# A change to a kernel

A Trainium2 kernel in Tile for eight cores. Each change is traced through the code before it is run; then its result is given, and at the end why.

## The inputs

From the reference program:

~~~python
D_MODEL = 2048
BATCH = 1
SEQ = 512
DEPTH = 1
HEAD_DIM = 64
A_HEADS = 16
A_KV_HEADS = 2
WINDOW = 128
BLOCK = 128
B_HEADS = 16
KV_RANK = 256
IDX_HEADS = 16
IDX_DIM = 64
TOPK_MAX = 256
NUM_BUCKETS = 32
MAX_DISTANCE = 128
D_FF = 5632
CONV_WIDTH = 3
EPS = 1e-6
NEG_INF = -1e30
IDX_SCALE = IDX_DIM ** -0.5 * IDX_HEADS ** -0.5
MIX_WIDTH = (A_HEADS + B_HEADS) * HEAD_DIM
A_Q = A_HEADS * HEAD_DIM
A_KV = A_KV_HEADS * HEAD_DIM
B_Q = B_HEADS * HEAD_DIM
I_Q = IDX_HEADS * IDX_DIM
IN_WIDTH = A_Q + 2 * A_KV + B_Q + KV_RANK + I_Q + IDX_DIM + IDX_HEADS
SPLIT_POINTS = (
    A_Q,
    A_Q + A_KV,
    A_Q + 2 * A_KV,
    A_Q + 2 * A_KV + B_Q,
    A_Q + 2 * A_KV + B_Q + KV_RANK,
    A_Q + 2 * A_KV + B_Q + KV_RANK + I_Q,
    A_Q + 2 * A_KV + B_Q + KV_RANK + I_Q + IDX_DIM,
)
kernel_name = "hymba_swa_dsa_convffn_adaln"
_drawn_inputs = setup_float32
def setup_float32(seed: int = 0) -> dict:
    key = jax.random.key(0)
    ks = jax.random.split(key, 20)
    f32 = jnp.float32
    nrm = lambda k, shape, s: jax.random.normal(k, shape, f32) * s
    return {
        "x": nrm(ks[0], (BATCH, SEQ, D_MODEL), 1.0),
        "c": nrm(ks[1], (BATCH, D_MODEL), 1.0),
        "w_mod": nrm(ks[2], (DEPTH, D_MODEL, 6 * D_MODEL), D_MODEL ** -0.5),
        "b_mod": nrm(ks[3], (DEPTH, 6 * D_MODEL), 0.02),
        "norm_attn": 1.0 + nrm(ks[4], (DEPTH, D_MODEL), 0.02),
        "w_in": nrm(ks[5], (DEPTH, D_MODEL, IN_WIDTH), D_MODEL ** -0.5),
        "attn_sinks": nrm(ks[6], (DEPTH, A_HEADS), 0.5),
        "kv_norm": 1.0 + nrm(ks[7], (DEPTH, KV_RANK), 0.02),
        "w_uk": nrm(ks[8], (DEPTH, B_HEADS, KV_RANK, HEAD_DIM), KV_RANK ** -0.5),
        "w_uv": nrm(ks[9], (DEPTH, B_HEADS, KV_RANK, HEAD_DIM), KV_RANK ** -0.5),
        "rel_bias": nrm(ks[10], (NUM_BUCKETS, A_HEADS + B_HEADS), 0.3),
        "w_out": nrm(ks[11], (DEPTH, MIX_WIDTH, D_MODEL), MIX_WIDTH ** -0.5),
        "norm_ffn": 1.0 + nrm(ks[12], (DEPTH, D_MODEL), 0.02),
        "w_up": nrm(ks[13], (DEPTH, D_MODEL, 2 * D_FF), D_MODEL ** -0.5),
        "conv_w": nrm(ks[14], (DEPTH, CONV_WIDTH, D_FF), CONV_WIDTH ** -0.5),
        "conv_b": nrm(ks[15], (DEPTH, D_FF), 0.02),
        "w_down": nrm(ks[16], (DEPTH, D_FF, D_MODEL), D_FF ** -0.5),
        "norm_final": 1.0 + nrm(ks[17], (D_MODEL,), 0.02),
    }
def setup_float32(seed=0):
    import zlib
    import numpy as np
    out = dict(_drawn_inputs(seed))
    spreads = {}
    factors = {'norm_attn': 5.738,
     'attn_sinks': 38.955,
     'kv_norm': 8.0,
     'norm_ffn': 4.123,
     'conv_b': 6.907,
     'norm_final': 8.224}
    for name, (base, spread) in spreads.items():
        noise = np.random.default_rng([zlib.crc32(name.encode()), seed]).standard_normal(out[name].shape)
        drawn = base * np.exp(spread * noise) if base else spread * noise
        out[name] = __import__('jax').numpy.asarray(drawn.astype(out[name].dtype))
    for name, factor in factors.items():
        out[name] = (out[name] * factor).astype(out[name].dtype)
    return out
def setup_inputs():
    return {k: jnp.asarray(v).astype(jnp.bfloat16) for k, v in setup_float32(0).items()}
~~~

## The kernel

This version passes the check below. Parts that the changes do not touch are left out, as marked.

~~~python
import math
import numpy as np
import ml_dtypes
import concourse.bass as bass
from concourse import mybir
F32 = mybir.dt.float32
F32R = mybir.dt.float32r
BF = mybir.dt.bfloat16
OP = mybir.AluOpType
AF = mybir.ActivationFunctionType
AX = mybir.AxisListType
G8 = [list(range(8))]
NEG = -1e30
NBF = ml_dtypes.bfloat16
# ... lines 15 to 22 left out
def kernel(tc, ins, outs):
    nc = tc.nc
    pe, act, dve, pool_e, sync = nc.tensor, nc.scalar, nc.vector, nc.gpsimd, nc.sync
    pid = nc.sync.partition_id()
# ... lines 27 to 51 left out
    c_oneh = nc.inline_tensor(oneh.astype(NBF), name="c_oneh")
    c_aug = nc.inline_tensor(aug.astype(NBF), name="c_aug")
    c_cm = nc.inline_tensor(cm.astype(NBF), name="c_cm")
    gscr = nc.dram_tensor("gscr", [4, 640], BF)
    w_mod, w_in = ins["w_mod"][0], ins["w_in"][0]
    x_d = ins["x"][0]
    win_v = w_in.rearrange("(k p) c -> p k c", p=128)
    wmod_v = w_mod.rearrange("(k p) c -> p k c", p=128)
    Pc = tc.sbuf_pool(name="persist", bufs=1)
    P = Pc.__enter__()
    PSc = tc.psum_pool(name="ps", bufs=1)
    PS = PSc.__enter__()
    I32 = mybir.dt.int32
    def rsqrt_ops(v, w, tag, put):
# ... lines 66 to 71 left out
        put(lambda: dve.tensor_scalar(out=yy.bitcast(I32), in0=tt.bitcast(I32), scalar1=-1, scalar2=0x5F3759DF, op0=OP.mult, op1=OP.add))
        put(lambda: dve.tensor_scalar(out=hh_, in0=v, scalar1=-0.5, scalar2=None, op0=OP.mult))
        for it in range(3):
            put(lambda: dve.tensor_tensor(out=tt, in0=yy, in1=yy, op=OP.mult))
            put(lambda: dve.tensor_tensor(out=tt, in0=tt, in1=hh_, op=OP.mult))
            put(lambda it=it: dve.scalar_tensor_tensor(out=(v if it == 2 else yy), in0=tt, scalar=1.5, in1=yy, op0=OP.add, op1=OP.mult))
    def rsqrt(v, w, tag):
        rsqrt_ops(v, w, tag, lambda f: f())
    def psA(name, shape=(128, 512), dt=F32):
        return PS.tile(list(shape), dt, name=name, tag="A", bufs=4)
    def psB(name, shape=(128, 512), dt=F32):
        return PS.tile(list(shape), dt, name=name, tag="B", bufs=2)
    def psX(name, shape=(128, 512), dt=F32):
        return PS.tile(list(shape), dt, name=name, tag="X", bufs=2)
# ... lines 86 to 99 left out
    rel = P.tile([34, 4], BF, name="rel")
    xown = P.tile([128, 4, 256], BF, name="xown")
    bst = P.tile([128, 4, 512], BF, name="bst")
    rst = P.tile([128, 4], F32, name="rst")
# ... lines 104 to 106 left out
    wt = P.tile([128, 16], F32, name="wt")
# ... lines 108 to 111 left out
    thr = P.tile([128, 1], F32, name="thr")
    snk = P.tile([128, 2], F32, name="snk")
    mid_c = tc.sbuf_pool(name="mid", bufs=1)
    M = mid_c.__enter__()
    kia = M.tile([128, 8, 2, 64], BF, name="kia")
    qr = M.tile([128, 2, 8, 64], BF, name="qr")
    cka = M.tile([128, 8, 2, 64], F32R, name="cka")
    mka = M.tile([128, 8, 256], BF, name="mka")
# ... lines 120 to 126 stand in the diff
    wqi = E.tile([128, 16, 128], BF, name="wqi")
    wkw = E.tile([128, 16, 80], BF, name="wkw")
    qih = E.tile([128, 16, 128], BF, name="qih")
    qil = E.tile([128, 16, 128], BF, name="qil")
    kwh = E.tile([128, 16, 80], BF, name="kwh")
    kwl = E.tile([128, 16, 80], BF, name="kwl")
    gj = E.tile([128, 128], F32, name="gj")
    wms = [E.tile([128, 16, 256], BF, name="wm%d" % s_) for s_ in range(2)]
    xT = E.tile([128, 16, 512], BF, name="xT")
    xTr = E.tile([128, 16, 512], F32R, name="xTr")
    xo = E.tile([128, 16, 2, 64], BF, name="xo")
    xor_ = E.tile([128, 16, 64], F32R, name="xor_")
# ... lines 139 to 145 stand in the diff
    qs = E.tile([128, 2, 8, 64], BF, name="qs")
    kf = E.tile([128, 64], F32, name="kf")
    S = E.tile([128, 256], F32, name="S")
    cand = E.tile([128, 128], F32, name="cand")
# ... lines 150 to 156 stand in the diff
    def seg_load(dst, s_):
        sync.dma_start(out=dst, in_=wmod_v[:, :, bass.ds(pid * 256 + s_ * 2048, 256)])
    def gate(dst, src):
        pool_e.tensor_copy(out=dst, in_=src)
    def matvec(wt_, s_):
        mp = psX("mp", (128, 2, 2))
        for q in range(2):
            for k in range(16):
                pe.matmul(mp[:, q, :], lhsT=wt_[:, k, q * 128:(q + 1) * 128], rhs=csl[:, k, :], start=(k == 0), stop=(k == 15))
        tmp = P.tile([128, 2], F32, name="mvt%d" % s_)
        dve.tensor_tensor(out=tmp[:], in0=mp[:, :, 0], in1=vec1[:, s_ * 2:2 + s_ * 2], op=OP.add)
        dve.tensor_tensor(out=mod[:, s_ * 2:s_ * 2 + 2], in0=tmp[:], in1=mp[:, :, 1], op=OP.add)
    def biascol(raw, lo_, n_, name, dup=False, scale=1.0):
        mp = psX("bp", (128, 2))
        for d in range(2 if dup else 1):
            for k in range(16):
                pe.matmul(mp[d * 64:d * 64 + n_, :], lhsT=raw[:, k, lo_:lo_ + n_], rhs=shl[:, k, :], start=(k == 0), stop=(k == 15))
        t0 = P.tile([128, 1], F32, name=name + "0")
        t = P.tile([128, 1], F32, name=name)
        act.activation(out=t0[:], in_=mp[:, 0:1], func=AF.Copy, scale=scale)
        act.activation(out=t[:], in_=mp[:, 1:2], func=AF.Identity, scale=scale, bias=t0[:])
        return t
    def biasrow(raw, lo_, n_, name):
        mp = psX("br", (2, n_))
        for k in range(16):
            pe.matmul(mp[:], lhsT=shl[:, k, :], rhs=raw[:, k, lo_:lo_ + n_], start=(k == 0), stop=(k == 15))
        t0 = P.tile([2, n_], F32, name=name + "0")
        act.copy(out=t0[:], in_=mp[:])
        mb = psX("brb", (128, n_))
        pe.matmul(mb[:], lhsT=onesf[0:2, :], rhs=t0[:], start=True, stop=True)
        t = P.tile([128, n_], F32, name=name)
        act.copy(out=t[:], in_=mb[:])
        return t
    def rowbc(col, name, ntile, w):
        bp_ = psX("rb", (128, ntile * w))
        dg = E.tile([128, ntile, w], F32, name=name + "d", tag="rbd%d" % ntile, bufs=1)
        for n in range(ntile):
            dve.tensor_scalar(out=dg[0:w, n, :], in0=identf[0:w, 0:w], scalar1=col[0:w, n:n + 1], scalar2=None, op0=OP.mult)
        for n in range(ntile):
            pe.matmul(bp_[:, n * w:(n + 1) * w], lhsT=onesf[0:w, :], rhs=dg[0:w, n, :], start=True, stop=True)
        t = E.tile([128, ntile * w], F32, name=name, tag="rbt%d" % ntile, bufs=1)
        act.copy(out=t[:], in_=bp_[:])
        return t
    def wftile(name, dt=F32R):
        return E.tile([128, 16, 128], dt, name=name, tag="wf", bufs=3)
    sched = tc.manual_schedule()
    sched.__enter__()
    act.dma_start(out=cst[:], in_=ins["c"][0].rearrange("(k p) -> k p", p=128))
    act.dma_start(out=cb[:], in_=c_bf[:, :])
    act.dma_start(out=stg1[12:28, :], in_=ins["norm_attn"][0].rearrange("(k p) -> k p", p=128))
    act.dma_start(out=stg1[30:32, :], in_=ins["kv_norm"][0].rearrange("(q p) -> q p", p=128))
    act.dma_start(out=stg1[0:12, :], in_=ins["b_mod"][0].rearrange("(s q p) -> s q p", s=6, p=128)[:, bass.ds(pida * 2, 2), :])
    act.dma_start(out=stg1[28:30, :], in_=ins["norm_ffn"][0].rearrange("(q p) -> q p", p=128)[bass.ds(pida * 2, 2), :])
    act.dma_start(out=wqi[:], in_=win_v[:, :, bass.ds(pida * 128 + 2560, 128)])
# ... lines 211 to 215 left out
    cp = psB("cp", (128, 16), BF)
# ... lines 217 to 222 left out
    warm = psA("warm")
# ... lines 224 to 226 left out
    vp1 = psB("vp1", (128, 32), BF)
    vec1 = P.tile([128, 32], F32, name="vec1")
    mp1 = psX("mp", (128, 2, 2))
    mp0 = psX("mp", (128, 2, 2))
# ... lines 231 to 236 left out
    for s_, mp_ in ((1, mp1), (0, mp0)):
        tmp = P.tile([128, 2], F32, name="mvt%d" % s_)
        dve.tensor_tensor(out=tmp[:], in0=mp_[:, :, 0], in1=vec1[:, s_ * 2:2 + s_ * 2], op=OP.add)
        dve.tensor_tensor(out=mod[:, s_ * 2:s_ * 2 + 2], in0=tmp[:], in1=mp_[:, :, 1], op=OP.add)
# ... lines 241 to 243 left out
    with tc.collective(replica_groups=G8, shared_outs=[m1a[:]], sems=1) as cc:
        inc = cc.remote_dma_broadcast_einops(m1a[:], m1s[:], remote_sem=cc.sems[0], repeat="R p f -> S p R f")
        cc.wait_inc(cc.sems[0], inc, acquire=[m1a[:]])
    def x_load(q):
        sync.dma_start(out=xs[:, :, q * 512:(q + 1) * 512], in_=x_v[:, :, q * 512:(q + 1) * 512])
    gate(wkw[0:1, 0, 0:1], m1s[0:1, 0:1])
    x_load(0)
    sync.dma_start(out=wkw[:], in_=win_v[:, :, 3584:3664])
# ... lines 252 to 254 left out
    sync.dma_start(out=cmask[:], in_=c_cm[bass.ds(pid, 1), :, :].rearrange("c p f -> (c p) f"))
    sync.dma_start(out=wka[:], in_=win_v[:, :, bass.ds(kvh * 64 + 1024, 64)])
    sync.dma_start(out=wva[:], in_=win_v[:, :, bass.ds(kvh * 64 + 1152, 64)])
    for rt in range(2):
        sync.dma_start(out=wuk[:, rt], in_=ins["w_uk"][0].rearrange("h (rt p) d -> rt p h d", p=128)[rt][:, bass.ds(pid * 2, 2), :])
        sync.dma_start(out=wuv[:, rt], in_=ins["w_uv"][0].rearrange("h (rt p) d -> rt p h d", p=128)[rt][:, bass.ds(pid * 2, 2), :])
    sync.dma_start(out=sinkb[:], in_=ins["attn_sinks"][0:1, bass.ds(pid * 2, 2)].to_broadcast([128, 2]))
    av = P.tile([128, 16], F32, name="av")
    shl = P.tile([128, 16, 2], BF, name="shl")
    avb = av[:].unsqueeze(2)
    dve.scalar_tensor_tensor(out=av[:].rearrange("p (r m) -> p r m", m=2), in0=m1a[:, :, 2:4], scalar=1.0, in1=vec1[:, 12:28].rearrange("p (r m) -> p r m", m=2), op0=OP.add, op1=OP.mult)
# ... lines 266 to 268 left out
    qif, kwf = wftile("qif", F32), wftile("kwf", F32)
    halves = [slice(0, 8), slice(8, 16)]
    for ks in halves:
        dve.tensor_tensor(out=qif[:, ks, :], in0=wqi[:, ks, :], in1=avb[:, ks].to_broadcast([128, 8, 128]), op=OP.mult)
        act.copy(out=qih[:, ks, :], in_=qif[:, ks, :])
# ... lines 274 to 276 left out
    bqi = biascol(wqi, 0, 128, "bqi")
    def xT_block(q):
        for h_ in range(2):
            xp = psA("xp", (128, 2, 512), BF)
# ... lines 281 to 285 left out
            if h_ == 0:
                act.copy(out=xT[:, ks, :], in_=xp[:])
            else:
                dve.tensor_copy(out=xT[:, ks, :], in_=xp[:])
        ks = slice(q * 4, q * 4 + 4)
        for d in range(2):
            v = xT[:, ks, :].rearrange("p k (n t) -> p k n t", n=4)[:, :, :, bass.ds(pidp * 16, 16)]
            pool_e.tensor_copy(out=xo[:, ks, d, :].rearrange("p k (n i) -> p k n i", n=4), in_=v)
    qip = psA("qip")
    def qi_block(q):
        for k in range(q * 4, q * 4 + 4):
            pe.matmul(qip[:], lhsT=qih[:, k, :], rhs=xT[:, k, :], start=(k == 0), stop=False)
            pe.matmul(qip[:], lhsT=qil[:, k, :], rhs=xT[:, k, :], start=False, stop=(k == 15))
    def x_sq(q, n, on_act):
        xi = xs[:, n, q * 512:(q + 1) * 512]
        if on_act:
            act.activation(out=junk_a, in_=xi, func=AF.Square, accum_out=ssqp[:, n, q:q + 1])
        else:
            dve.scalar_tensor_tensor(out=junk_d, in0=xi, scalar=1.0, in1=xi, op0=OP.mult, op1=OP.mult, accum_out=ssqp[:, n, q:q + 1])
    xT_block(0)
    for ks in halves:
        pool_e.tensor_tensor(out=kwf[:, ks, 0:80], in0=wkw[:, ks, :], in1=avb[:, ks].to_broadcast([128, 8, 80]), op=OP.mult)
    for n in range(4):
        x_sq(0, n, n < 2)
    bki = biascol(wkw, 0, 64, "bki", dup=True)
    xT_block(1)
    qi_block(0)
    for ks in halves:
        act.copy(out=kwh[:, ks, :], in_=kwf[:, ks, 0:80])
        pool_e.tensor_tensor(out=kwl[:, ks, :], in0=kwf[:, ks, 0:80], in1=kwh[:, ks, :], op=OP.subtract)
# ... lines 316 to 324 left out
        x_sq(3, n, n < 2)
    gr = psB("gr", (128, 128))
    for k in range(16):
        l = xo[:, k].rearrange("p d t -> p (d t)")
        pe.matmul(gr[:], lhsT=l, rhs=l, start=(k == 0), stop=(k == 15))
    qi_block(3)
    pool_e.tensor_tensor(out=wvs[:], in0=wva[:], in1=avb.to_broadcast([128, 16, 64]), op=OP.mult)
    wq3 = M.tile([128, 8192], BF, name="wq3", tag="oga", bufs=1)
# ... lines 333 to 341 stand in the diff
    dve.tensor_reduce(out=st5[:, 0:4], in_=ssqp[:], axis=AX.X, op=OP.add)
    dve.tensor_copy(out=st5[:, 4:5], in_=stdo[:])
    dve.tensor_scalar(out=st5[:], in0=st5[:], scalar1=1.0 / 2048, scalar2=1e-6, op0=OP.mult, op1=OP.add)
    dve.tensor_copy(out=rs5[:], in_=st5[:])
    rsqrt(rs5[:], 5, "x")
# ... lines 347 to 356 stand in the diff
    qf = E.tile([128, 512], F32, name="qf", tag="pj", bufs=1)
    dve.scalar_tensor_tensor(out=qf[:], in0=stdB[:], scalar=bqi[:], in1=qip[:], op0=OP.mult, op1=OP.add)
# ... lines 359 to 364 stand in the diff
            for d in range(2):
                pe.matmul(kip[d * 64:(d + 1) * 64, :], lhsT=w_[:, k, 0:64], rhs=xo[:, k, 0, :], start=(k == 0 and w_ is kwh), stop=(k == 15 and w_ is kwl))
    dve.tensor_tensor(out=kf[:], in0=kip[:], in1=rBo[:], op=OP.mult)
    dve.tensor_scalar(out=kf[:], in0=kf[:], scalar1=bki[:], scalar2=None, op0=OP.add)
    dve.tensor_copy(out=kis[:, 0, :], in_=kf[:])
    dve.tensor_tensor(out=kis[:, 1, :], in0=kf[:], in1=kis[:, 0, :], op=OP.subtract)
    dve.tensor_tensor(out=qsv[:, 1], in0=qfv, in1=qsv[:, 0], op=OP.subtract)
    with tc.collective(replica_groups=G8, shared_outs=[qr[:], kia[:]], sems=2) as cc:
        inc2 = cc.remote_dma_broadcast_einops(kia[:], kis[:], remote_sem=cc.sems[1], repeat="R p b t -> S p R b t")
# ... lines 374 to 394 stand in the diff
    sync.dma_start(out=bst[:], in_=src)
    sync.dma_start(out=xown[:], in_=x_v[:, :, bass.ds(pid * 256, 256)])
    sync.dma_start(out=nfin[:], in_=ins["norm_final"][bass.ds(pid * 256, 256)].unsqueeze(0).to_broadcast([128, 256]))
    for w in range(3):
        sync.dma_start(out=stg[w * 6:w * 6 + 5, :], in_=ins["conv_w"][0][w, bass.ds(pid * 704, 640)].rearrange("(j p) -> j p", p=128))
# ... lines 400 to 412 stand in the diff
        pool_e.tensor_tensor(out=wcf[rt][:], in0=wckv[:, :, rt * 128:(rt + 1) * 128], in1=avb.to_broadcast([128, 16, 128]), op=OP.mult)
    wc_scale(0)
# ... lines 415 to 421 stand in the diff
        for r2 in range(2):
            R = rp * 2 + r2
            for ti, (qx, kx) in enumerate(((0, 0), (1, 0), (0, 1))):
                for g in range(2):
                    for j in range(2):
# ... lines 427 to 442 stand in the diff
        act.copy(out=t1[:], in_=pp[:])
        pool_e.tensor_tensor(out=t2[:], in0=t1[:], in1=rstB[:], op=OP.mult)
        o = M.tile([128, 512], F32R, name=name, tag=name, bufs=1)
        act.activation(out=o[:], in_=t2[:], func=AF.Identity, bias=b_[:], scale=scale)
        return o
    sel = {"r": 0}
    fill = []
    def fillers(n_):
        for _ in range(min(n_, len(fill))):
            fill.pop(0)()
    def select(n_, per=0):
        for r in range(sel["r"], sel["r"] + n_):
            cur = S if r == 0 else wk
            dve.max(out=cand[:, r * 8:(r + 1) * 8], in_=cur[:])
            fillers(per)
            if r < 15:
# ... lines 459 to 483 stand in the diff
        sps = [psA("sA%d" % j, (128, 256)) for j in range(2)]
        for j in range(2):
            o = sps[j][:, 0:nk]
            pe.matmul(o, lhsT=qaT[j * 64:(j + 1) * 64, n * 128:(n + 1) * 128], rhs=kaT[j * 64:(j + 1) * 64, kb0 * 128:kb0 * 128 + nk], start=True, stop=False)
            pe.matmul(o, lhsT=rident, rhs=bst[:, j, 512 - nk:512], start=False, stop=True)
        sw[n] = dict(sps=sps, kb0=kb0, nk=nk)
    def swa_max(n):
        d = sw[n]
        sps, nk = d["sps"], d["nk"]
        d["nm"] = nm = P.tile([128, 2], F32, name="nmA", tag="nmA", bufs=4)
        for j in range(2):
            dve.tensor_reduce(out=nm[:, j:j + 1], in_=sps[j][:, 0:nk], axis=AX.X, op=OP.max)
    def swa_soft(n):
        d = sw[n]
        sps, nk, nm = d["sps"], d["nk"], d["nm"]
        den, es = [P.tile([128, 2], F32, name=x + "A", tag=x + "A", bufs=4) for x in ("den", "es")]
        for j in range(2):
            pool_e.tensor_scalar(out=nm[:, j:j + 1], in0=nm[:, j:j + 1], scalar1=snk[:, j:j + 1], scalar2=-1.0, op0=OP.max, op1=OP.mult)
        pr = M.tile([128, 2, 256], BF, name="prA", tag="prA", bufs=2)
        for j in range(2):
            act.activation(out=pr[:, j, 0:nk], in_=sps[j][:, 0:nk], func=AF.Exp, bias=nm[:, j:j + 1], accum_out=den[:, j:j + 1])
        for j in range(2):
            act.activation(out=es[:, j:j + 1], in_=snk[:, j:j + 1], func=AF.Exp, bias=nm[:, j:j + 1])
        pool_e.tensor_tensor(out=den[:], in0=den[:], in1=es[:], op=OP.add)
        pool_e.tensor_tensor(out=den[:], in0=den[:], in1=mone[:], op=OP.pow)
        for j in range(2):
            pool_e.tensor_scalar(out=pr[:, j, 0:nk], in0=pr[:, j, 0:nk], scalar1=den[:, j:j + 1], scalar2=None, op0=OP.mult)
        d["pr"] = pr
    oap = psB("oap")
    def swa_pv(n):
        d = sw[n]
        pr, kb0, nb = d["pr"], d["kb0"], d["nk"] // 128
        tpp = psB("tpA", (128, 2, 2, 128), BF)
        for j in range(2):
            for b in range(nb):
                pe.transpose(tpp[:, j, b, :], pr[:, j, b * 128:(b + 1) * 128], ident)
        pt = M.tile([128, 2, 2, 128], BF, name="ptA", tag="ptA", bufs=2)
        act.copy(out=pt[:, :, 0:nb, :], in_=tpp[:, :, 0:nb, :])
# ... lines 522 to 542 stand in the diff
        fill.append(lambda rt=rt: dve.scalar_tensor_tensor(out=kcs[:, rt, :], in0=ckf[:, rt, :], scalar=vec1[:, 30 + rt:31 + rt], in1=crs[:], op0=OP.mult, op1=OP.mult))
    swa_max(0)
    select(1, 1)
# ... lines 546 to 570 stand in the diff
    dve.tensor_reduce(out=thr[:], in_=mx, axis=AX.X, op=OP.min)
# ... lines 572 to 582 stand in the diff
    late_c = tc.sbuf_pool(name="late", bufs=1, reuse_waits="tile")
    L = late_c.__enter__()
    wus = [L.tile([128, 8, 1408], BF, name="wu0")]
    actl = L.tile([128, 2, 8, 512], BF, name="actl")
    wo = L.tile([128, 16, 256], BF, name="wo")
    wus.append(L.tile([128, 8, 1408], BF, name="wu1"))
    wd = L.tile([128, 6, 8, 256], BF, name="wd")
    h2t = L.tile([128, 8256], BF, name="h2t")
    h2a = h2t[:, 0:8192].rearrange("p (m r t) -> p m r t", m=2, r=8)
    wup_v = ins["w_up"][0].rearrange("(r m p) c -> p m r c", m=2, p=128)
    wdn_v = ins["w_down"][0].rearrange("(r f) c -> r f c", r=8)
    def wu_load(m_, h_):
        w = wus[m_]
        if h_ == 0:
            sync.dma_start(out=w[:, :, 0:704], in_=wup_v[:, m_, :, bass.ds(pid * 704, 704)])
            sync.dma_start(out=w[:, :, 704:768], in_=wup_v[:, m_, :, bass.ds(pid * 704 + 5632 + 640, 64)])
        else:
            sync.dma_start(out=w[:, :, 768:1408], in_=wup_v[:, m_, :, bass.ds(pid * 704 + 5632, 640)])
# ... lines 601 to 607 left out
    vp = psX("vp", (128, 24), BF)
    pe.transpose(vp[:], stg[:], ident[0:24, 0:24])
    vec = P.tile([128, 24], F32, name="vec")
    act.copy(out=vec[:], in_=vp[:])
    gate(wo[0:1, 0, 0:1], mka[0:1, 0, 0:1])
    sync.dma_start(out=wo[:], in_=ins["w_out"][0].rearrange("(k p) c -> p k c", p=128)[:, :, bass.ds(pid * 256, 256)])
    seg_load(segv[0], 4)
    ccv = cka[:].rearrange("p r b (n i) -> p b n r i", n=4)
    wukr = L.tile([128, 2, 128], F32R, name="wukr")
    pool_e.tensor_copy(out=wukr[:], in_=wuk[:].rearrange("p r h d -> p r (h d)"))
    kBT = L.tile([128, 512], F32R, name="kBT", tag="kBT", bufs=1)
    kbp = psA("kbp")
    for rt in range(2):
        pe.matmul(kbp[:], lhsT=wukr[:, rt, :], rhs=ccv[:, rt], start=(rt == 0), stop=(rt == 1))
    act.copy(out=kBT[:], in_=kbp[:])
    vbp = psA("vbp")
    cnat = L.tile([128, 2, 512], BF, name="cnat", tag="cnat", bufs=1)
    for rt in range(2):
        pool_e.tensor_copy(out=cnat[:, rt, :].rearrange("p (n r i) -> p n r i", n=4, r=8), in_=ccv[:, rt])
    for n in range(4):
        for rt in range(2):
            pe.matmul(vbp[:, n * 128:(n + 1) * 128], lhsT=cnat[:, rt, n * 128:(n + 1) * 128], rhs=wuv[:, rt].rearrange("p h d -> p (h d)"), start=(rt == 0), stop=(rt == 1))
    vB = L.tile([128, 4, 128], BF, name="vB")
    act.copy(out=vB[:], in_=vbp[:].rearrange("p (n d) -> p n d", n=4))
    sched.__exit__(None, None, None)
# ... lines 633 to 639 stand in the diff
    s2v = sh2a[:].rearrange("p r m -> p m r")
    pool_e.tensor_copy(out=shl2[:, :, :, 0], in_=s2v)
    pool_e.tensor_tensor(out=shl2[:, :, :, 1], in0=s2v, in1=shl2[:, :, :, 0], op=OP.subtract)
    matvec(segv[0], 4)
    a2 = P.tile([128, 2], F32, name="a2")
    pool_e.tensor_scalar(out=a2[:], in0=mod[:, 8:10], scalar1=1.0, scalar2=None, op0=OP.add)
    pool_e.tensor_tensor(out=a2[:], in0=a2[:], in1=vec1[:, 28:30], op=OP.mult)
    xoT = P.tile([128, 2, 512], BF, name="xoT")
    xtp = psB("xtp", (128, 2, 512), BF)
# ... lines 649 to 651 left out
    act.copy(out=xoT[:], in_=xtp[:])
    mix = [psX("mix%d" % m_) for m_ in range(2)]
    obp = psB("obp")
    def attnB(n):
        nk = (n + 1) * 128
        for j in range(2):
            sp = psA("sB")
# ... lines 659 to 661 left out
            for g in range((nk + 255) // 256 if n else 0):
                wd_ = min(256, nk - g * 256)
                pe.matmul(sp[:, g * 256:g * 256 + wd_], lhsT=ident, rhs=mka[:, g * 4 + n, 0:wd_], start=False, stop=(g * 256 + wd_ == nk))
            nm = P.tile([128, 1], F32, name="nmB", tag="nmB", bufs=4)
            den = P.tile([128, 1], F32, name="denB", tag="denB", bufs=4)
            dve.tensor_reduce(out=nm[:], in_=o, axis=AX.X, op=OP.max, negate=True)
            pr = L.tile([128, 512], BF, name="prB", tag="prB", bufs=4)
            act.activation(out=pr[:, 0:nk], in_=o, func=AF.Exp, bias=nm[:], accum_out=den[:])
            dve.reciprocal(out=den[:], in_=den[:])
            dve.tensor_scalar(out=pr[:, 0:nk], in0=pr[:, 0:nk], scalar1=den[:], scalar2=None, op0=OP.mult)
            tpp = psB("tpB", (128, 4, 128), BF)
            for b in range(n + 1):
                pe.transpose(tpp[:, b, :], pr[:, b * 128:(b + 1) * 128], ident)
            pt = L.tile([128, 4, 128], BF, name="ptB", tag="ptB", bufs=3)
            if j == 0:
                act.copy(out=pt[:, 0:n + 1, :], in_=tpp[:, 0:n + 1, :])
            else:
                dve.tensor_copy(out=pt[:, 0:n + 1, :], in_=tpp[:, 0:n + 1, :])
            for b in range(n + 1):
                pe.matmul(obp[j * 64:(j + 1) * 64, n * 128:(n + 1) * 128], lhsT=vB[:, b, j * 64:(j + 1) * 64], rhs=pt[:, b, :], start=(b == 0), stop=(b == n))
    attnB(0)
    for m_ in range(2):
        for R in range(8):
            pe.matmul(mix[m_][:], lhsT=wo[:, R, m_ * 128:(m_ + 1) * 128], rhs=oga[:, 0, R, :], start=(R == 0), stop=False)
    attnB(3)
# ... lines 687 to 693 stand in the diff
    wu_load(1, 0)
    UPJ = [5, 0, 1, 2, 3, 4]
    def biasup(m_):
        bup = psB("bup", (128, 11, 2))
        for t_ in range(11):
            for k in range(8):
                pe.matmul(bup[:, t_, :], lhsT=wus[m_][:, k, t_ * 128:(t_ + 1) * 128], rhs=shl2[:, m_, k, :], start=(k == 0), stop=(k == 7))
        t = P.tile([128, 11], F32, name="bu%d" % m_)
        act.copy(out=t[:], in_=bup[:, :, 0])
        dve.tensor_tensor(out=t[:], in0=t[:], in1=bup[:, :, 1], op=OP.add)
# ... lines 704 to 706 left out
    y1 = L.tile([128, 2, 512], BF, name="y1", tag="cnat", bufs=1)
    sq = L.tile([128, 2, 512], F32R, name="sq", tag="sq", bufs=1)
    for m_ in range(2):
        for R in range(8):
            pe.matmul(mix[m_][:], lhsT=wo[:, 8 + R, m_ * 128:(m_ + 1) * 128], rhs=oga[:, 1, R, :], start=False, stop=(R == 7))
        dve.scalar_tensor_tensor(out=x1[:, m_, :], in0=mix[m_][:], scalar=mod[:, 4 + m_:5 + m_], in1=xoT[:, m_, :], op0=OP.mult, op1=OP.add)
        act.activation(out=y1[:, m_, :], in_=x1[:, m_, :], func=AF.Copy, scale=a2[:, m_:m_ + 1])
        with tc.collective(replica_groups=G8, shared_outs=[h2a[:, m_]], sems=1) as cc:
            inc = cc.remote_dma_broadcast_einops(h2a[:, m_], y1[:, m_, :], remote_sem=cc.sems[0], repeat="R p f -> S p R f")
            cc.wait_inc(cc.sems[0], inc, acquire=[h2a[:, m_]])
        act.activation(out=sq[:, m_, :], in_=x1[:, m_, :], func=AF.Square)
    sqr = psB("sqr", (1, 512))
# ... lines 719 to 721 left out
    act.copy(out=sqw[:], in_=sqr[:])
    sqp = psB("sqp", (128, 4))
# ... lines 724 to 728 left out
    with tc.collective(replica_groups=G8, shared_outs=[ssa[:]], sems=1) as cc:
        inc = cc.remote_dma_broadcast_einops(ssa[:], sqs[:], remote_sem=cc.sems[0], repeat="R p f -> S p R f")
        cc.wait_inc(cc.sems[0], inc, acquire=[ssa[:]])
    gate(wus[1][0:1, 0, 768:769], y1[0:1, 0, 0:1])
    wu_load(1, 1)
    gate(wd[0:1, 0, 0, 0:1], h2a[0:1, 1, 0, 0:1])
    for j in UPJ:
        w_ = 128 if j < 5 else 64
        sync.dma_start(out=wd[0:w_, j], in_=wdn_v[:, j * 128:j * 128 + w_, bass.ds(pid * 256, 256)].rearrange("r p c -> p r c"))
    seg_load(segv[1], 5)
    matvec(segv[1], 5)
    actm = M.tile([128, 2, 8, 512], BF, name="actm", tag="oga", bufs=1)
    slots = [actl[:, 0], actl[:, 1], actm[:, 0], actm[:, 1]]
    acta = {j: slots[i % 4] for i, j in enumerate(UPJ)}
    yp = [(psB if n < 2 else psX)("yp%d" % n, (128, 256)) for n in range(4)]
# ... lines 744 to 747 left out
    def up_half(t_, m_):
        if m_ == 0:
            ups[t_] = psA("up")
        for R in range(8):
            pe.matmul(ups[t_][:], lhsT=wus[m_][:, R, t_ * 128:(t_ + 1) * 128], rhs=h2a[:, m_, R, :], start=(m_ == 0 and R == 0), stop=(m_ == 1 and R == 7))
    first4 = [5, 0, 6, 1]
    for t_ in first4:
        up_half(t_, 0)
    rs2t = P.tile([128, 4], F32, name="rs2t")
    dve.tensor_reduce(out=rs2t[:], in_=ssa[:].rearrange("p r n -> p n r"), axis=AX.X, op=OP.add)
    dve.tensor_scalar(out=rs2t[:], in0=rs2t[:], scalar1=1.0 / 2048, scalar2=1e-6, op0=OP.mult, op1=OP.add)
    rsqrt(rs2t[:], 4, "2")
    rs2p = psB("rs2p")
    rs2d = L.tile([128, 4, 128], F32, name="rs2d", tag="kBT", bufs=1)
# ... lines 762 to 765 left out
    act.copy(out=rs2[:], in_=rs2p[:])
    x1t = L.tile([128, 4, 256], F32, name="x1t")
    for n2 in range(2):
        xp1 = psB("xp1", (128, 2, 256))
# ... lines 770 to 773 left out
        act.copy(out=x1t[:, n2 * 2:n2 * 2 + 2, :], in_=xp1[:])
    bu = biasup(1)
    dve.tensor_tensor(out=bu[:], in0=bu[:], in1=bu0[:], op=OP.add)
    c2 = P.tile([128, 6], F32, name="c2")
    ee = P.tile([128, 6, 2], F32, name="ee")
    pool_e.tensor_tensor(out=ee[:, :, 1], in0=bu[:, 0:6], in1=vec[:, 0:6], op=OP.mult)
    pool_e.tensor_tensor(out=c2[:], in0=bu[:, 0:6], in1=vec[:, 6:12], op=OP.mult)
    pool_e.tensor_tensor(out=ee[:, :, 0], in0=ee[:, :, 1], in1=c2[:], op=OP.add)
    pool_e.tensor_tensor(out=c2[:], in0=bu[:, 0:6], in1=vec[:, 12:18], op=OP.mult)
    pool_e.tensor_tensor(out=c2[:], in0=c2[:], in1=ee[:, :, 0], op=OP.add)
    pool_e.tensor_tensor(out=c2[:], in0=c2[:], in1=vec[:, 18:24], op=OP.add)
    for t_ in first4:
        up_half(t_, 1)
    g2d = L.tile([128, 2, 128], F32, name="g2d")
    g2p = psB("g2p", (128, 256))
    for m_ in range(2):
        pool_e.tensor_scalar(out=g2d[:, m_, :], in0=identf, scalar1=mod[:, 10 + m_:11 + m_], scalar2=None, op0=OP.mult)
        pe.matmul(g2p[:, m_ * 128:(m_ + 1) * 128], lhsT=onesf[:], rhs=g2d[:, m_, :], start=True, stop=True)
    g2b = L.tile([128, 256], F32, name="g2b")
    act.copy(out=g2b[:], in_=g2p[:])
    for ji, j in enumerate(UPJ):
        w_ = 128 if j < 5 else 64
        for t_ in ((j, j + 6) if j < 5 else (5,)):
            if t_ not in first4:
                up_half(t_, 0)
                up_half(t_, 1)
# ... lines 800 to 804 left out
        t1 = M.tile([128, 512], F32, name="t1", tag="relt%d" % (ji % 2), bufs=1)
        dve.tensor_tensor(out=t1[:], in0=ups[j][:], in1=rs2[:], op=OP.mult)
        cw = [vec[0:w_, i * 6 + j:i * 6 + j + 1] for i in range(3)]
        cv = M.tile([128, 512], F32, name="cv", tag=("qaT", "kaT")[ji % 2], bufs=1)
        act.activation(out=cv[0:w_, :], in_=t1[0:w_, :], func=AF.Identity, scale=cw[2], bias=c2[0:w_, j:j + 1])
        dve.scalar_tensor_tensor(out=cv[0:w_, 1:512], in0=t1[0:w_, 0:511], scalar=cw[1], in1=cv[0:w_, 1:512], op0=OP.mult, op1=OP.add)
        dve.scalar_tensor_tensor(out=cv[0:w_, 2:512], in0=t1[0:w_, 0:510], scalar=cw[0], in1=cv[0:w_, 2:512], op0=OP.mult, op1=OP.add)
        dve.tensor_tensor(out=cv[0:w_, 0:2], in0=cv[0:w_, 0:2], in1=ee[0:w_, j, :], op=OP.subtract)
        act.activation(out=cv[0:w_, :], in_=cv[0:w_, :], func=AF.Silu)
        asd = M.tile([128, 512], BF, name="asd", tag="prA", bufs=2)
        if j < 5:
            t2 = M.tile([128, 512], F32, name="t2", tag="qbT", bufs=1)
            dve.tensor_tensor(out=t2[:], in0=ups[j + 6][:], in1=rs2[:], op=OP.mult)
            dve.scalar_tensor_tensor(out=asd[:], in0=t2[:], scalar=bu[:, 6 + j:7 + j], in1=cv[:], op0=OP.add, op1=OP.mult)
        else:
            g64 = M.tile([64, 512], F32, name="g64", tag="qbT", bufs=1)
            act.activation(out=g64[:], in_=t1[64:128, :], func=AF.Identity, bias=bu[64:128, 5:6])
            dve.tensor_tensor(out=asd[0:64, :], in0=cv[0:64, :], in1=g64[:], op=OP.mult)
        dst = acta[j][0:w_]
        with tc.collective(replica_groups=G8, shared_outs=[dst], sems=1) as cc:
            inc = cc.remote_dma_broadcast_einops(dst, asd[0:w_, :], remote_sem=cc.sems[0], repeat="R p f -> S p R f")
            cc.wait_inc(cc.sems[0], inc, acquire=[dst])
    x2 = L.tile([128, 4, 256], F32, name="x2", tag="sq", bufs=1)
# ... lines 828 to 831 left out
    for n in range(4):
# ... lines 833 to 841 left out
        dve.tensor_tensor(out=x2[:, n, :], in0=x2[:, n, :], in1=x1t[:, n, :], op=OP.add)
        act.activation(out=fj[:], in_=x2[:, n, :], func=AF.Square, accum_out=fo[:, n, 128:129])
        dve.tensor_tensor(out=fo[:, n, 0:128].bitcast(BF), in0=x2[:, n, :], in1=nfin[:], op=OP.mult)
        with tc.collective(replica_groups=G8, shared_outs=[fa[:, n]], sems=1) as cc:
            inc = cc.remote_dma_broadcast_einops(fa[:, n], fo[:, n, :], remote_sem=cc.sems[0], repeat="R p c -> S p R c")
            cc.wait_inc(cc.sems[0], inc, acquire=[fa[:, n]])
        f = frs[:, n:n + 1]
        dve.tensor_reduce(out=f, in_=fa[:, n, :, 128:129].rearrange("p r o -> p o r"), axis=AX.X, op=OP.add)
# ... lines 850 to 859 left out
~~~

## The check

Each version is built for the chip and then run in the instruction-level simulator with its race detector on. The run must end, and the outputs must be finite and agree with the reference within bounds. A version can fail by a data race, a semaphore race, a deadlock, NaN or inf, wrong values, a read of memory that it has not written, or a refusal by the build. The simulator fills memory that was never written with NaN and refuses most reads of bytes that still belong to an earlier tile. Tile gives a tile its slot at its first write; tiles of one tag take their slots in the order in which the code first writes them, while other ready work may be reordered; a deadlock over slots is found when the kernel is built. The race detector takes semaphore waits and drains, with what follows from them, as order. Queue order serves between TensorE's matmuls and transposes, except in the row-tile case below; on another engine it does not order a compute instruction's write after an earlier compute instruction's read, whatever the distance. It also counts as data races, when nothing orders them, two engines on one PSUM bank and 32-partition quadrant, reads included; two matmuls from different row tiles of one tiling mode into one bank and quadrant; and two Pool instructions in which different Q7 cores both read or both write the same 16 partitions, the cores being counted from each operand's start partition. A wait on an engine's compute instruction covers its earlier compute instructions. Most reads of SBUF or PSUM bytes last written under another tensor's name are refused, padding included.

## Change 1, to the kernel above

~~~diff
--- before.py
+++ after.py
@@ -120,7 +120,7 @@
     va = M.tile([128, 4, 64], BF, name="va")
     oT = [M.tile([128, 512], BF, name="oT%d" % a_) for a_ in range(2)]
     rel_t = [M.tile([128, 2, 256], F32, name="relt%d" % i, tag="relt%d" % i, bufs=1) for i in range(2)]
-    junk_a, junk_d = (t_[:].rearrange("p a b -> p (a b)").bitcast(BF)[:, 0:512] for t_ in rel_t)
+    junk_a, junk_d = (t_[:].rearrange("p a b -> p (a b)").bitcast(BF)[:, 0:512] for t_ in rel_t[:2])
     early_c = tc.sbuf_pool(name="early", bufs=1)
     E = early_c.__enter__()
     xs = M.tile([128, 4, 2048], BF, name="xs", tag="oga", bufs=1)
@@ -139,7 +139,8 @@
     wka = E.tile([128, 16, 64], BF, name="wka")
     wva = E.tile([128, 16, 64], BF, name="wva")
     wvs = E.tile([128, 16, 64], BF, name="wvs")
-    vaf = E.tile([128, 4, 64], F32, name="vaf")
+    vaf = E.tile([128, 2, 64], F32, name="vaf")
+    vaf2 = E.tile([128, 4, 64], F32, name="vaf2")
     cmask = E.tile([128, 256], BF, name="cmask")
     onehs = E.tile([34, 640], BF, name="onehs")
     gs = E.tile([4, 640], BF, name="gs")
@@ -150,7 +151,7 @@
     wk = E.tile([128, 256], F32, name="wk")
     mx = wk[:, 0:128]
     ckf = E.tile([128, 2, 64], F32, name="ckf")
-    cq, cks = vaf[:, 0:2, :], vaf[:, 2:4, :]
+    cq, cks = gj[:].rearrange("p (a b) -> p a b", a=2), vaf[:]
     ssqp = P.tile([128, 4, 4], F32, name="ssqp")
     x_v = x_d.rearrange("(n p) d -> p n d", p=128)
     kvh = pid // 4
@@ -333,9 +334,13 @@
     wckv = wq3[:, 0:4096].rearrange("p (k c) -> p k c", c=256)
     wqa = wq3[:, 4096:6144].rearrange("p (k c) -> p k c", c=128)
     wqb = wq3[:, 6144:8192].rearrange("p (k c) -> p k c", c=128)
+    sync.dma_start(out=onehs[:], in_=c_oneh[:, :])
+    sync.dma_start(out=rel[32:34, :], in_=c_aug[:, :])
+    for a in range(2):
+        sync.dma_start(out=rel[0:32, a * 2:a * 2 + 2], in_=ins["rel_bias"][:, bass.ds(pid * 2 + 16 * a, 2)])
     sync.dma_start(out=wqa, in_=win_v[:, :, bass.ds(pid * 128, 128)])
     sync.dma_start(out=wckv, in_=win_v[:, :, 2304:2560])
-    sync.dma_start(out=wqb, in_=win_v[:, :, bass.ds(pid * 128 + 1280, 128)])
+    dve.tensor_copy(out=xTr[:, 0:4, :], in_=xT[:, 0:4, :])
     dve.scalar_tensor_tensor(out=gj[:], in0=gr[:], scalar=1.0, in1=identf, op0=OP.mult, op1=OP.mult, accum_out=stdo[:])
     st5 = P.tile([128, 5], F32, name="st5")
     rs5 = P.tile([128, 5], F32, name="rs5")
@@ -347,10 +352,11 @@
     dve.tensor_tensor(out=st5[:], in0=st5[:], in1=rs5[:], op=OP.mult)
     rst, std, rsto, stdo = rs5[:, 0:4], st5[:, 0:4], rs5[:, 4:5], st5[:, 4:5]
     wkaf = wftile("wkaf")
-    for k in range(12):
+    for k in range(16):
         act.activation(out=wkaf[:, k, :].rearrange("p (d c) -> p d c", d=2), in_=wka[:, k, :].unsqueeze(1).to_broadcast([128, 2, 64]), func=AF.Copy, scale=av[:, k:k + 1])
     stdB = rowbc(std, "stdB", 4, 128)
     rBo = rowbc(rsto, "rBo", 1, 64)
+    dve.tensor_copy(out=xTr[:, 4:8, :], in_=xT[:, 4:8, :])
     for k_ in (2, 3):
         pool_e.tensor_copy(out=xTr[:, k_ * 4:k_ * 4 + 4, :], in_=xT[:, k_ * 4:k_ * 4 + 4, :])
     pool_e.tensor_copy(out=xor_[:], in_=xo[:, :, 0, :])
@@ -359,6 +365,11 @@
     qsv = qs[:].rearrange("p x s (n i) -> p x n s i", n=4)
     qfv = qf[:].rearrange("p (n s i) -> p n s i", n=4, s=8)
     act.copy(out=qsv[:, 0], in_=qfv)
+    gp, gp2 = psX("gp", (4, 512)), psX("gp2", (4, 128))
+    pe.matmul(gp[:], lhsT=rel[:], rhs=onehs[:, 0:512], start=True, stop=True)
+    pe.matmul(gp2[:], lhsT=rel[:], rhs=onehs[:, 512:640], start=True, stop=True)
+    act.copy(out=gs[:, 0:512], in_=gp[:])
+    act.copy(out=gs[:, 512:640], in_=gp2[:])
     kip = psB("kip", (128, 64))
     for k in range(16):
         for w_ in (kwh, kwl):
@@ -374,21 +385,14 @@
         inc = cc.remote_dma_broadcast_einops(qr[:], qs[:], remote_sem=cc.sems[0], rearrange="R p x S t -> S p x R t")
         cc.wait_inc(cc.sems[1], inc2, acquire=[kia[:]])
         cc.wait_inc(cc.sems[0], inc, acquire=[qr[:]])
-    sync.dma_start(out=onehs[:], in_=c_oneh[:, :])
-    sync.dma_start(out=rel[32:34, :], in_=c_aug[:, :])
-    for a in range(2):
-        sync.dma_start(out=rel[0:32, a * 2:a * 2 + 2], in_=ins["rel_bias"][:, bass.ds(pid * 2 + 16 * a, 2)])
     bwi = biasrow(wkw, 64, 16, "bwi")
     wip = psB("wip", (128, 16))
     for k in range(16):
         for w_ in (kwh, kwl):
             pe.matmul(wip[:], lhsT=xo[:, k].rearrange("p d t -> p (d t)"), rhs=w_[:, k, 64:80], start=(k == 0 and w_ is kwh), stop=(k == 15 and w_ is kwl))
     dve.scalar_tensor_tensor(out=wt[:], in0=bwi[:], scalar=stdo, in1=wip[:], op0=OP.mult, op1=OP.add)
-    gp, gp2 = psX("gp", (4, 512)), psX("gp2", (4, 128))
-    pe.matmul(gp[:], lhsT=rel[:], rhs=onehs[:, 0:512], start=True, stop=True)
-    pe.matmul(gp2[:], lhsT=rel[:], rhs=onehs[:, 512:640], start=True, stop=True)
-    act.copy(out=gs[:, 0:512], in_=gp[:])
-    act.copy(out=gs[:, 512:640], in_=gp2[:])
+    gate(wq3[0:1, 6144:6145], qs[0:1, 1, 0, 0:1])
+    sync.dma_start(out=wqb, in_=win_v[:, :, bass.ds(pid * 128 + 1280, 128)])
     sync.dma_start(out=gscr[:, :], in_=gs[:])
     base = gscr[:, :]
     src = bass.AP(base.tensor, 0, [[1, 128], [640, 4], [1, 512]])
@@ -400,13 +404,9 @@
         sync.dma_start(out=stg[w * 6 + 5:w * 6 + 6, 0:64], in_=ins["conv_w"][0][w:w + 1, bass.ds(pid * 704 + 640, 64)])
     sync.dma_start(out=stg[18:23, :], in_=ins["conv_b"][0][bass.ds(pid * 704, 640)].rearrange("(j p) -> j p", p=128))
     sync.dma_start(out=stg[23:24, 0:64], in_=ins["conv_b"][0:1, bass.ds(pid * 704 + 640, 64)])
-    for k in range(12, 16):
-        act.activation(out=wkaf[:, k, :].rearrange("p (d c) -> p d c", d=2), in_=wka[:, k, :].unsqueeze(1).to_broadcast([128, 2, 64]), func=AF.Copy, scale=av[:, k:k + 1])
-    rstB = rowbc(rst, "rstB", 4, 128)
-    for k_ in (0, 1):
-        dve.tensor_copy(out=xTr[:, k_ * 4:k_ * 4 + 4, :], in_=xT[:, k_ * 4:k_ * 4 + 4, :])
     wqaf = wftile("wqaf")
-    pool_e.tensor_tensor(out=wqaf[:], in0=wqa, in1=avb.to_broadcast([128, 16, 128]), op=OP.mult)
+    for k in range(16):
+        act.activation(out=wqaf[:, k, :], in_=wqa[:, k, :], func=AF.Copy, scale=av[:, k:k + 1])
     wcf = []
     def wc_scale(rt):
         wcf.append(wftile("wcf%d" % rt))
@@ -415,7 +415,15 @@
     pool_e.tensor_copy(out=snk[:], in_=sinkb[:])
     mone = P.tile([128, 2], F32, name="mone")
     pool_e.memset(mone[:], -1.0)
+    def proj(wf):
+        pp = psA("pp")
+        for k in range(16):
+            pe.matmul(pp[:], lhsT=wf[:, k, :], rhs=xTr[:, k, :], start=(k == 0), stop=(k == 15))
+        return pp
+    kap = proj(wkaf)
+    wc_scale(1)
     kcv = kia[:].rearrange("p r b (n i) -> p b n r i", n=4)
+    rel_t += [E.tile([128, 2, 256], F32, name="relx%d" % i, tag=("pj", "pk")[i], bufs=1) for i in range(2)]
     first = True
     for rp in range(4):
         sps = [psA("sp%d" % j, (128, 2, 256)) for j in range(2)]
@@ -427,16 +435,12 @@
                         pe.matmul(sps[j][g * 64:(g + 1) * 64, r2, :], lhsT=qr[j * 64:(j + 1) * 64, qx, R, :],
                                   rhs=kcv[j * 64:(j + 1) * 64, kx, 2 * g:2 * g + 2], start=(ti == 0), stop=(ti == 2))
         for j in range(2):
-            act.activation(out=rel_t[j][:], in_=sps[j][:], func=AF.Relu)
+            rt_ = rel_t[(rp % 2) * 2 + j]
+            act.activation(out=rt_[:], in_=sps[j][:], func=AF.Relu)
             for r2 in range(2):
                 h = (rp * 2 + r2) * 2 + j
-                dve.scalar_tensor_tensor(out=S[:], in0=rel_t[j][:, r2, :], scalar=wt[:, h:h + 1], in1=(cmask[:] if first else S[:]), op0=OP.mult, op1=OP.add)
+                dve.scalar_tensor_tensor(out=S[:], in0=rt_[:, r2, :], scalar=wt[:, h:h + 1], in1=(cmask[:] if first else S[:]), op0=OP.mult, op1=OP.add)
                 first = False
-    def proj(wf):
-        pp = psA("pp")
-        for k in range(16):
-            pe.matmul(pp[:], lhsT=wf[:, k, :], rhs=xTr[:, k, :], start=(k == 0), stop=(k == 15))
-        return pp
     def proj_out(pp, b_, name, scale):
         t1 = E.tile([128, 512], F32, name=name + "1", tag="pj", bufs=1)
         t2 = E.tile([128, 512], F32, name=name + "2", tag="pk", bufs=1)
@@ -459,25 +463,24 @@
                 dve.match_replace(out=wk[:], in_to_replace=cand[:, r * 8:(r + 1) * 8], in_values=cur[:], imm_value=-3e38)
                 fillers(per)
         sel["r"] += n_
+    rstB = rowbc(rst, "rstB", 4, 128)
     select(6)
-    kap = proj(wkaf)
     bka = biascol(wka, 0, 64, "bka", dup=True)
     kaT = proj_out(kap, bka, "kaT", 1.0)
-    wc_scale(1)
     bqa = biascol(wqa, 0, 128, "bqa", scale=0.125)
     qap = proj(wqaf)
     qaT = proj_out(qap, bqa, "qaT", 0.125)
-    bva = biasrow(wva, 0, 64, "bva")
-    vap = psB("vap", (128, 4, 64))
-    for n in range(4):
+    bck = [biascol(wckv, rt * 128, 128, "bck%d" % rt) for rt in range(2)]
+    ckp = psX("ckp", (128, 2, 64))
+    for rt in range(2):
         for k in range(16):
-            pe.matmul(vap[:, n, :], lhsT=xT[:, k, n * 128:(n + 1) * 128], rhs=wvs[:, k, :], start=(k == 0), stop=(k == 15))
-    for n in range(4):
-        act.activation(out=vaf[:, n, :], in_=vap[:, n, :], func=AF.Copy, scale=rst[:, n:n + 1])
-    pool_e.tensor_tensor(out=va[:], in0=vaf[:], in1=bva[:].unsqueeze(1).to_broadcast([128, 4, 64]), op=OP.add)
-    wqbf = wftile("wqbf")
-    pool_e.tensor_tensor(out=wqbf[:], in0=wqb, in1=avb.to_broadcast([128, 16, 128]), op=OP.mult)
-    bck = [biascol(wckv, rt * 128, 128, "bck%d" % rt) for rt in range(2)]
+            pe.matmul(ckp[:, rt, :], lhsT=wcf[rt][:, k, :], rhs=xor_[:, k, :], start=(k == 0), stop=(k == 15))
+    for rt in range(2):
+        act.copy(out=cq[:, rt, :], in_=ckp[:, rt, :])
+        pool_e.tensor_tensor(out=ckf[:, rt, :], in0=cq[:, rt, :], in1=rBo[:], op=OP.mult)
+    for rt in range(2):
+        act.activation(out=ckf[:, rt, :], in_=ckf[:, rt, :], func=AF.Identity, bias=bck[rt][:])
+        act.activation(out=cks[:, rt, :], in_=ckf[:, rt, :], func=AF.Square)
     sw = {}
     def swa_logits(n):
         kb0, nk = max(n - 1, 0), (256 if n else 128)
@@ -522,21 +525,18 @@
         for j in range(2):
             for b in range(nb):
                 pe.matmul(oap[j * 64:(j + 1) * 64, n * 128:(n + 1) * 128], lhsT=va[:, kb0 + b, :], rhs=pt[:, j, b, :], start=(b == 0), stop=(b == nb - 1))
-    ckp = psX("ckp", (128, 2, 64))
-    for rt in range(2):
-        for k in range(16):
-            pe.matmul(ckp[:, rt, :], lhsT=wcf[rt][:, k, :], rhs=xor_[:, k, :], start=(k == 0), stop=(k == 15))
-    for rt in range(2):
-        act.copy(out=cq[:, rt, :], in_=ckp[:, rt, :])
-        pool_e.tensor_tensor(out=ckf[:, rt, :], in0=cq[:, rt, :], in1=rBo[:], op=OP.mult)
-        act.activation(out=ckf[:, rt, :], in_=ckf[:, rt, :], func=AF.Identity, bias=bck[rt][:])
-        act.activation(out=cks[:, rt, :], in_=ckf[:, rt, :], func=AF.Square)
     csp = psX("csp", (128, 64))
     for rt in range(2):
         pe.matmul(csp[:], lhsT=onesf[:], rhs=cks[:, rt, :], start=(rt == 0), stop=(rt == 1))
     swa_logits(0)
     swa_logits(1)
-    select(3)
+    wqbf = wftile("wqbf")
+    pool_e.tensor_tensor(out=wqbf[:], in0=wqb, in1=avb.to_broadcast([128, 16, 128]), op=OP.mult)
+    bva = biasrow(wva, 0, 64, "bva")
+    vap = psX("vap", (128, 4, 64))
+    for n in range(4):
+        for k in range(16):
+            pe.matmul(vap[:, n, :], lhsT=xT[:, k, n * 128:(n + 1) * 128], rhs=wvs[:, k, :], start=(k == 0), stop=(k == 15))
     fill.append(lambda: dve.tensor_scalar(out=crs[:], in0=csp[:], scalar1=1.0 / 256, scalar2=1e-6, op0=OP.mult, op1=OP.add))
     rsqrt_ops(crs[:], 64, "c", fill.append)
     for rt in range(2):
@@ -546,25 +546,28 @@
     swa_max(1)
     swa_soft(0)
     swa_soft(1)
+    for n in range(4):
+        act.activation(out=vaf2[:, n, :], in_=vap[:, n, :], func=AF.Copy, scale=rst[:, n:n + 1])
+    pool_e.tensor_tensor(out=va[:], in0=vaf2[:], in1=bva[:].unsqueeze(1).to_broadcast([128, 4, 64]), op=OP.add)
     bqb = biascol(wqb, 0, 128, "bqb", scale=0.125)
+    swa_logits(2)
     qbp = proj(wqbf)
     swa_pv(0)
-    swa_logits(2)
     swa_pv(1)
     select(3, 2)
     fillers(99)
-    with tc.collective(replica_groups=G8, shared_outs=[cka[:]], sems=1) as cc:
+    with tc.collective(replica_groups=G8, shared_outs=[cka[:]], sems=1, stream="c") as cc:
         inc = cc.remote_dma_broadcast_einops(cka[:], kcs[:], remote_sem=cc.sems[0], repeat="R p b t -> S p R b t")
         cc.wait_inc(cc.sems[0], inc, acquire=[cka[:]])
     swa_max(2)
     swa_soft(2)
     qbT = proj_out(qbp, bqb, "qbT", 0.125)
     swa_logits(3)
-    select(1)
+    select(2)
     swa_max(3)
     swa_soft(3)
     swa_pv(2)
-    select(2)
+    select(4)
     mg = psX("mg", (128, 128))
     pe.matmul(mg[:], lhsT=swapf, rhs=cand[:, ::-1], start=True, stop=True)
     dve.tensor_tensor(out=mx, in0=cand[:], in1=mg[:], op=OP.max)
@@ -572,11 +575,11 @@
     dve.tensor_scalar(out=msk[:], in0=S[:], scalar1=thr[:], scalar2=NEG, op0=OP.is_lt, op1=OP.mult)
     swa_pv(3)
     act.copy(out=oT[0][:], in_=oap[:])
-    with tc.collective(replica_groups=G8, shared_outs=[mka[:]], sems=1) as cc:
+    with tc.collective(replica_groups=G8, shared_outs=[mka[:]], sems=1, stream="m") as cc:
         inc = cc.remote_dma_broadcast_einops(mka[:], msk[:], remote_sem=cc.sems[0], repeat="R (q i) f -> S (R i) q f", sizes={"q": 8, "i": 16})
         cc.wait_inc(cc.sems[0], inc, acquire=[mka[:]])
     oga = M.tile([128, 2, 8, 512], BF, name="oga", tag="oga", bufs=1)
-    with tc.collective(replica_groups=G8, shared_outs=[oga[:, 0]], sems=1) as cc:
+    with tc.collective(replica_groups=G8, shared_outs=[oga[:, 0]], sems=1, stream="o") as cc:
         inc = cc.remote_dma_broadcast_einops(oga[:, 0], oT[0][:], remote_sem=cc.sems[0], repeat="R p f -> S p R f")
         cc.wait_inc(cc.sems[0], inc, acquire=[oga[:, 0]])
     early_c.__exit__(None, None, None)
@@ -633,7 +636,7 @@
     sh2a = P.tile([128, 8, 2], F32, name="sh2a")
     m2s = P.tile([128, 2], F32, name="m2s")
     pool_e.tensor_copy(out=m2s[:], in_=mod[:, 6:8])
-    with tc.collective(replica_groups=G8, shared_outs=[sh2a[:]], sems=1) as cc:
+    with tc.collective(replica_groups=G8, shared_outs=[sh2a[:]], sems=1, stream="s") as cc:
         inc = cc.remote_dma_broadcast_einops(sh2a[:], m2s[:], remote_sem=cc.sems[0], repeat="R p f -> S p R f")
         cc.wait_inc(cc.sems[0], inc, acquire=[sh2a[:]])
     shl2 = P.tile([128, 2, 8, 2], BF, name="shl2")
@@ -687,7 +690,7 @@
     attnB(2)
     attnB(1)
     act.copy(out=oT[1][:], in_=obp[:])
-    with tc.collective(replica_groups=G8, shared_outs=[oga[:, 1]], sems=1) as cc:
+    with tc.collective(replica_groups=G8, shared_outs=[oga[:, 1]], sems=1, stream="o2") as cc:
         inc = cc.remote_dma_broadcast_einops(oga[:, 1], oT[1][:], remote_sem=cc.sems[0], repeat="R p f -> S p R f")
         cc.wait_inc(cc.sems[0], inc, acquire=[oga[:, 1]])
     gate(wus[1][0:1, 0, 0:1], oga[0:1, 1, 0, 0:1])
~~~

### Trace

1. The diff, in order.
- `junk_a, junk_d` take `rel_t[:2]`.
- `vaf` shrinks to [128,2,64] and `vaf2` [128,4,64] is new. `cq` becomes a view of `gj`, `cks` becomes `vaf[:]`.
- The `onehs`/`rel` loads move ahead of `wqa`, and the `wqb` load moves later behind a `gate`. The `xTr` copies for k 0..7 move up.
- `wkaf` is scaled in one loop of 16. `gp`/`gp2` (tag X) move before `kip`.
- `wqaf` moves from Pool to ScalarE. `kap` and `wc_scale(1)` move before the index loop.
- `rel_t` gains two tiles on tags `pj`/`pk`, and `rstB` moves after the loop.
- The `ckp` block moves up. `vap` moves from tag B to X, and `wqbf`, `bva`, `vap` and `va` move down. `swa_logits(2)` precedes `qbp`.
- The `select` counts change, and five collectives get `stream=`.

2. `junk_a` and `junk_d` unpack at once, when `rel_t` has two entries, so the slice yields two views. The later `rel_t +=` does not touch them.

3. Does `cq` fit `gj`? `gj` is [128,128] F32, and the view with a=2 is [128,2,64]. VectorE writes `gj` as the throwaway output beside `accum_out=stdo[:]`, and no printed line reads those values. `act.copy(out=cq[:, rt, :]...)` writes each half before Pool reads it. Both views belong to the same tile, so its name owns the bytes. The write-after-write pair crosses engines on one tile, which the tile dependency tracking covers. `cks` is fully written by the two Square activations before `csp` reads it.

4. `vaf2`: four activations, n=0..3, fill all four rows, then Pool reads `vaf2[:]` to write `va`. `swa_pv(0)`, the first reader of `va`, comes after. The pool grows by 512 bytes a partition; the P tiles are partly left out, so no total can be formed.

5. Are `rel` and `onehs` complete for the moved `gp`? Rows 32:34 come from `c_aug`, and rows 0:32 from a=0 (columns 0:2) and a=1 (columns 2:4). All of [34,4] is written. `onehs` is loaded whole. `gs` columns 0:512 and 512:640 are both written before the `gscr` store.

6. `gate(wq3[0:1, 6144:6145], qs[0:1, 1, 0, 0:1])`: element 6144 is the first of `wqb`. Both sides are one bf16 element in SBUF, legal on Pool. The following DMA overwrites that element, so it waits for the gate, and `wqb` is then complete for `bqb` and `wqbf`, far below. The gate needs `qsv[:, 1]`, which VectorE issues earlier from `qf`. `qf` does not need `wqb`, so no cycle arises. `wckv` (0:4096) and `wqa` (4096:6144) do not overlap the gate.

7. Is `xTr` whole for `kap`? k 0..3 and 4..7 are written by VectorE, 8..11 and 12..15 by Pool, all before `kap`. `wkaf` now gets k 0..15 from one loop. `wqaf` on ScalarE has a bf16 input, F32R output and `av[:, k:k+1]` as scale, computing the former product.

8. Tag `wf`, 3 slots: `qif`, `kwf`, `wkaf` fill them. `wqaf` and `wcf0` take the first two. `wcf1` needs `wkaf` released, and the `kap` matmuls now stand directly before `wc_scale(1)`. If they stood after the loop, Pool would only wait longer; here the release is near. `wqbf` follows `qap` and `ckp`, so a slot is free.

9. Can tag A (4 banks) lock? `kap` holds one bank through the loop. rp=0 takes two more, leaving one. rp=1 takes that one and one released by a rp=0 Relu; rp=3 does the same. Fixed rotation would hit `kap`, but slots come from a free pool, which the held `oap` beside cycling `tpA` in a two-slot tag also requires. After the loop `kap` is copied out, then `qap`. `swa_logits(0)` and `(1)` take four. `swa_logits(2)` takes the pair freed by the Exp of `swa_soft(0)`, and `qbp` one freed by `swa_soft(1)`. Neither softmax needs later TensorE work. `swa_logits(3)` uses the other freed bank and one from `swa_soft(2)` or the `qbT` copy. It closes.

10. Tag X, 2 banks: `stdB` and `rBo` are copied out before `gp` and `gp2` take both. Their ScalarE copies follow at once, then `br`, `brb`. Later `bck0`, `bck1` and `ckp` pass through, then `csp` holds one bank until the first filler. `br`, `brb` and `vap` use the other in turn. `bqb` needs `csp` or `vap` released. The first filler runs in `select(1, 1)` after `swa_max(0)`, which needs only logits already issued. `vap` is read after `swa_soft(1)`. No return edge from `bqb` exists.

11. `vap`'s four groups in one bank run one after another on disjoint columns. By the Trainium skill's PSUM page, a first matmul clears bits and not data, so finished groups keep their values. The same holds for `ckp`.

12. Tags `pj`/`pk`: `qf` is 2048 bytes, and so are `relx0`/`relx1`. `qf` is last read by the `qsv[:, 1]` subtract, before rp=1. Index `(rp % 2) * 2 + j` gives 0,1 / 2,3 / 0,1 / 2,3. Each Relu fills its whole tile. `kaT1` and `kaT2` come after the loop's last reads.

13. `rstB` shares `rbt4` with `stdB`, whose last reader is `qf`. The first read of `rstB` is in `proj_out(kap, ...)`, called after the moved line. `bka` likewise precedes its call.

14. Do the selections still total 16? Before: 6+3+1+3+1+2. After: 6+1+3+2+4 = 16, so r runs 0..15, `cand` is full at 128 columns, and r=15 skips the replace. `fillers(99)` empties the list before `kcs` is sent.

15. The `stream=` names on `cka`, `mka`, `oga[:, 0]`, `sh2a` and `oga[:, 1]`: every collective keeps its own `sems=1` and its own `cc.wait_inc(..., acquire=...)`. Destinations are separate tiles or separate halves of `oga`, so no two streams write the same bytes. `oga` takes its slot after `wq3` is released by `bqb` and `wqbf`. How a stream allots queues is not printed, and the Trainium skill does not say.

16. Weighing: no fault followed from the printed lines. The riskiest new access is the index loop's use of tag A while `kap` holds a bank, closed by the Relu activations that free each `sps` pair. The remaining doubt lies with the stream names and the small growth in space. The forecast is that the version passes.

Verdict before the run: it passes the check (chance of passing: 75 in 100).

### Result

The version passed the check.

## Why change 1 passed

A near version deadlocked:

~~~text
concourse.bass_interp.DeadlockException: Deadlock detected!
Tile oga_1460 (needed by I-1818, InstRemoteDMABroadcastHostgenTriggerAnt from kernel.py::693) is waiting for a slot of tag 'oga' (without tag= or offset=, a tile's tag is its name) of pool 'mid' (bufs=1); all of that tag's slots are held by wq3_545.
Tile br_698 (needed by I-699, InstMatmult from kernel.py::183) is waiting for a slot of tag 'X' of pool 'ps' (bufs=2); all of that tag's slots are held by gp2_619, gp_618.
If the tiles on a line above must be live at the same time, raise bufs= for their tag or give some of them another tag.
[cut]
~~~

From that version to this one:

~~~diff
--- before.py
+++ after.py
@@ -369,4 +369,6 @@
     pe.matmul(gp[:], lhsT=rel[:], rhs=onehs[:, 0:512], start=True, stop=True)
     pe.matmul(gp2[:], lhsT=rel[:], rhs=onehs[:, 512:640], start=True, stop=True)
+    act.copy(out=gs[:, 0:512], in_=gp[:])
+    act.copy(out=gs[:, 512:640], in_=gp2[:])
     kip = psB("kip", (128, 64))
     for k in range(16):
@@ -390,6 +392,4 @@
             pe.matmul(wip[:], lhsT=xo[:, k].rearrange("p d t -> p (d t)"), rhs=w_[:, k, 64:80], start=(k == 0 and w_ is kwh), stop=(k == 15 and w_ is kwl))
     dve.scalar_tensor_tensor(out=wt[:], in0=bwi[:], scalar=stdo, in1=wip[:], op0=OP.mult, op1=OP.add)
-    act.copy(out=gs[:, 0:512], in_=gp[:])
-    act.copy(out=gs[:, 512:640], in_=gp2[:])
     gate(wq3[0:1, 6144:6145], qs[0:1, 1, 0, 0:1])
     sync.dma_start(out=wqb, in_=win_v[:, :, bass.ds(pid * 128 + 1280, 128)])
~~~

The easiest place to break is tag `X`, which has two slots. `gp, gp2 = psX(...), psX(...)` takes both, and the next user is `br` inside `biasrow(wkw, 64, 16, "bwi")`. Here `act.copy(out=gs[:, 0:512], in_=gp[:])` and `act.copy(out=gs[:, 512:640], in_=gp2[:])` stand directly after the two matmuls and before that call. ScalarE therefore frees both banks before it reaches the copy of `br`.

The near version put those two copies after `bwi`. `br` then needed a bank that only the `gs` copies could release. On ScalarE they stood behind `act.copy(out=t0[:], in_=mp[:])`, which waits for the matmuls into `br`. The code is inside `tc.manual_schedule()`, and the Trainium skill's PSUM page calls the ScalarE queue strict FIFO, so the ring closes.

The message names it: `br_698` waits for tag `X`, all slots held by `gp2_619, gp_618`. The line about `oga_1460` and `wq3_545` is likely a consequence, since the later readers of `wq3` are behind the stall.

The later `X` users also drain. `csp` is freed by the first filler in `select(1, 1)`, and `vap` by the four activations before `bqb`. Neither release depends on the matmuls of `bqb`.

On a chip. No chip run of this version is shown, and a pass in the simulator leaves that open.

The trace in hindsight. The forecast was right. Step 10 decided it: "Their ScalarE copies follow at once, then `br`, `brb`", which is exactly the line order that the near version lacked. It did not spell out that a later placement would close a ring through the ScalarE queue.

Step 9 rested on free-pool allocation of tag `A`, and step 15 left the stream names open. The pass settles both for the build and the simulator. It also settles that space suffices, which step 4 could not sum because lines are left out.

To carry over. When a PSUM producer is moved ahead of another user of its tag, count the tag's slots. Then, where all of them are held, check that a copy which frees one stands, on its engine's queue, before any copy that waits for the next user's matmuls.
